# A change to a kernel

A Trainium2 kernel in raw Bass. Each change is traced through the code before it is run; then its result is given, and at the end why.

## The inputs

From the reference program:

~~~python
D_MODEL = 2048
BATCH = 1
SEQ = 256
DEPTH = 1
DEC_BATCH = 1
DEC_SEQ = 64
PAST_LEN = 256
CHUNK = 64
M_HEADS = 8
M_DK = 128
M_DV = 128
F_BIAS = 3.0
A_HEADS = 8
A_KV = 2
A_DH = 128
I_HEADS = 8
I_DH = 64
TOPK_MAX = 256
Q_BLOCK = 128
N_MEM = 256
C_HEADS = 4
C_DH = 256
N_BRANCH = 3
BRANCH_W = 1024
D_FF = 5632
CONV_W = 3
ROPE_THETA = 500000.0
ROPE_FRAC = 4
EPS = 1e-6
NEG = -1e30
IN_SPLITS = (M_HEADS * M_DK, M_HEADS * M_DK, M_HEADS * M_DV, M_HEADS * M_DV, M_HEADS, M_HEADS,
             A_HEADS * A_DH, A_KV * A_DH, A_KV * A_DH, I_HEADS * I_DH, I_DH, I_HEADS,
             C_HEADS * C_DH, N_BRANCH * D_MODEL)
IN_WIDTH = sum(IN_SPLITS)
kernel_name = "hybrid_mlstm_dsa_memxattn_convffn_step"
_drawn_inputs = setup_inputs
def setup_inputs(seed: int = 0) -> dict:
    key = jax.random.key(seed)
    ks = jax.random.split(key, 28)
    f32 = jnp.float32
    def nrm(k, shape, scale=1.0):
        return jax.random.normal(k, shape, f32) * scale
    F2 = 2 * D_FF
    return {
        "x_prompt": nrm(ks[0], (BATCH, SEQ, D_MODEL)),
        "x_sample": nrm(ks[1], (DEC_BATCH, DEC_SEQ, D_MODEL)),
        "mem_prompt": nrm(ks[2], (BATCH, N_MEM, D_MODEL)),
        "cache_dsa_k": nrm(ks[3], (DEPTH, DEC_BATCH, PAST_LEN, A_KV, A_DH)),
        "cache_dsa_v": nrm(ks[4], (DEPTH, DEC_BATCH, PAST_LEN, A_KV, A_DH)),
        "cache_dsa_kidx": nrm(ks[5], (DEPTH, DEC_BATCH, PAST_LEN, I_DH)),
        "state_mlstm_C": nrm(ks[6], (DEPTH, DEC_BATCH, M_HEADS, M_DV, M_DK), M_DK ** -0.5),
        "state_mlstm_n": nrm(ks[7], (DEPTH, DEC_BATCH, M_HEADS, M_DK), M_DK ** -0.5),
        "state_mlstm_m": nrm(ks[8], (DEPTH, DEC_BATCH, M_HEADS)),
        "state_ffn_conv": nrm(ks[9], (DEPTH, DEC_BATCH, CONV_W - 1, F2)),
        "cache_mem_k": nrm(ks[10], (DEPTH, DEC_BATCH, N_MEM, C_HEADS, C_DH)),
        "cache_mem_v": nrm(ks[11], (DEPTH, DEC_BATCH, N_MEM, C_HEADS, C_DH)),
        "g_mix": 1.0 + nrm(ks[12], (DEPTH, D_MODEL), 0.05),
        "w_in": nrm(ks[13], (DEPTH, D_MODEL, IN_WIDTH), D_MODEL ** -0.5),
        "b_igate": nrm(ks[14], (DEPTH, M_HEADS), 0.1),
        "b_fgate": F_BIAS + nrm(ks[15], (DEPTH, M_HEADS), 0.5),
        "w_branch": nrm(ks[16], (DEPTH, N_BRANCH, BRANCH_W, D_MODEL), BRANCH_W ** -0.5),
        "w_out": nrm(ks[17], (DEPTH, D_MODEL, D_MODEL), D_MODEL ** -0.5),
        "g_mem": 1.0 + nrm(ks[18], (DEPTH, D_MODEL), 0.05),
        "w_mem_kv": nrm(ks[19], (DEPTH, D_MODEL, 2 * C_HEADS * C_DH), D_MODEL ** -0.5),
        "g_ffn": 1.0 + nrm(ks[20], (DEPTH, D_MODEL), 0.05),
        "w_up": nrm(ks[21], (DEPTH, D_MODEL, F2), D_MODEL ** -0.5),
        "conv_w": nrm(ks[22], (DEPTH, CONV_W, F2), CONV_W ** -0.5),
        "conv_b": nrm(ks[23], (DEPTH, F2), 0.02),
        "w_down": nrm(ks[24], (DEPTH, D_FF, D_MODEL), D_FF ** -0.5),
        "g_final": 1.0 + nrm(ks[25], (D_MODEL,), 0.05),
    }
def setup_inputs(seed=0):
    import zlib
    import numpy as np
    out = dict(_drawn_inputs(seed))
    spreads = {}
    factors = {'conv_b': 4.487}
    for name, (base, spread) in spreads.items():
        noise = np.random.default_rng([zlib.crc32(name.encode()), seed]).standard_normal(out[name].shape)
        drawn = base * np.exp(spread * noise) if base else spread * noise
        out[name] = __import__('jax').numpy.asarray(drawn.astype(out[name].dtype))
    for name, factor in factors.items():
        out[name] = (out[name] * factor).astype(out[name].dtype)
    return out
~~~

## The kernel

This version passes the check below. Parts that the changes do not touch are left out, as marked.

~~~python
from contextlib import ExitStack, contextmanager
import numpy as np
import concourse.bass as bass
from concourse import mybir
F32 = mybir.dt.float32
F32R = mybir.dt.float32r
ACT = mybir.ActivationFunctionType
ALU = mybir.AluOpType
AX = mybir.AxisListType
ds = bass.ds
P = 128
D = 2048
TP, TS = 256, 64
T = TP + TS
# ... lines 15 to 19 left out
MH, AH, IH, CHD = 8, 8, 8, 4
NMEM = 256
FF = 5632
FT = FF // P
GROUPS = 4
GT = FT // GROUPS
# ... lines 26 to 39 left out
RING = 4
UK = 8
# ... lines 42 to 45 left out
U_Q, T_Q = U_A + MH * 8, T_A + MH * 4
U_G, T_G = U_Q + AH * 2, T_Q + AH
U_O, T_O = U_G + KT * 9, T_G + KT * 6
U_F, T_F = U_O + KT * 2, T_O + KT
# ... lines 50 to 58 stand in the diff
                                                              for n in range(4)]
KV_LAST = {j: (kind, h) for j, (kind, h, n) in enumerate(KV_UNITS) if n == 3}
# ... lines 61 to 65 left out
C_ID, C_ONE, C_TRI = 0, 128, 256
C_COS128, C_SIN128, C_COS64, C_SIN64 = (384 + n * T for n in range(4))
C_ADM = 384 + 4 * T
CW = C_ADM + KEYS
# ... lines 70 to 73 left out
def shape_tables():
# ... lines 75 to 80 left out
    for d, oc, os in ((128, C_COS128, C_SIN128), (64, C_COS64, C_SIN64)):
        r, half = d // 4, d // 8
# ... lines 83 to 93 left out
class Steps:
    def __init__(self, eng, sem):
        self.eng, self.sem, self.n, self.base = eng, sem, 0, 0
    def did(self, ins):
        ins.then_inc(self.sem, 1)
        self.n += 1
    def settle(self):
        self.eng.wait_ge(self.sem, self.base + self.n)
# ... lines 102 to 131 left out
def layer(nc, a, o):
    with ExitStack() as ctx:
        BASE = (nc.sbuf_base + 63) // 64 * 64
        END = nc.sbuf_usable_end - BASE
        R_RING = 0
        R_XN = R_RING + 3 * RING * UK * P * 4
# ... lines 138 to 140 left out
        R_K = R_BB + 2 * 8 * T * 4
        R_S = R_K + CW * 4
        R_W = R_S + 4224
        def at(name, off, shape, dt=F32):
            size = int(np.prod(shape)) * 4
            assert off + size <= END, name
            return nc.alloc_sbuf_tensor_at(name, [P] + shape, dt, offset=BASE + off)
        class Region:
            def __init__(self, off, end):
                self.off, self.end = off, end
            def __call__(self, name, shape, dt=F32):
                t = at(name, self.off, shape, dt)
                self.off += (int(np.prod(shape)) * 4 + 31) // 32 * 32
                assert self.off <= self.end, (name, self.off, self.end)
                return t
# ... lines 156 to 162 left out
        K = at("shape_consts", R_K, [CW])
        ident = K[:, C_ID:C_ID + P]
        small = Region(R_S, R_W)
        gcols = small("norm_gains", [4, KT])
        ccols = small("conv_cols", [6, 2 * FT])
# ... lines 168 to 175 stand in the diff
        mv = wc("mem_v_tokens", [CHD, 2, 256])
        minv = wc("mem_inverse_rms", [NMEM])
# ... lines 178 to 195 left out
        R_WB = R_W + 28928
# ... lines 197 to 214 left out
        xr = rb("gate_rows", [2, XW])
# ... lines 216 to 221 left out
        mrow, arow, zrow = ra("m_rows", [T]), ra("ig_minus_b", [T]), ra("zeros", [T])
        wa = Region(R_W, R_WB)
        a_buf = wa("a_features", [2, 4, T])
        DE = wa("decays", [2, XW])
        kw = wa("k_weighted", [3, P])
# ... lines 227 to 236 stand in the diff
        qs = wp("q_sample", [2, 2, TS])
        qsh = wp("q_swapped", [T])
        wq = Region(R_W, R_W + 4 * 4 * T)
# ... lines 240 to 246 stand in the diff
        mghi = wg("merged_hi", [KT, T], F32R)
        mglo = wg("merged_lo", [KT, T], F32R)
        kg = Region(R_K + C_COS128 * 4, R_S)
# ... lines 250 to 262 left out
        ybuf = wf("y", [T])
        fnv = wf("ffn_norm_var", [3, T])
# ... lines 265 to 271 stand in the diff
        def sem(name):
            return ctx.enter_context(nc.semaphore(name))
        tables_in, cache_in, gains_in, ident_in, rows_in = (sem(n) for n in ("tables_in", "cache_in", "gains_in", "identity_in",
                                                                             "rows_in"))
        mem_in, x_in = [sem(f"mem_in{n}") for n in range(4)], [sem(f"x_in{n}") for n in range(4)]
        mem_first, raw_first, hi_first, lo_first = (sem(n + "_first") for n in ("mem", "raw", "w_hi", "w_lo"))
        raw_in = [sem(f"raw_in{n}") for n in range(RING)]
        w_hi, w_lo, w_used = sem("w_hi"), sem("w_lo"), sem("w_used")
        bank_read = [sem("bank_read0"), sem("bank_read1")]
        act_own, dve_own = sem("act_own"), sem("dve_own")
        sp_passed, pool_passed, dve_passed = (sem(n) for n in ("sp_passed", "pool_passed", "dve_passed"))
# ... lines 283 to 285 left out
        sums, variances, roots = sem("sums"), sem("variances"), sem("roots")
        n_x, n_hi, n_lo = sem("norm_x"), sem("norm_hi"), sem("norm_lo")
        hT_in = sem("hT_in")
        c_kf, c_raw, c_ck, c_cv, c_mvn, c_ko, c_vo = (sem("c_" + n) for n in (
            "k_features", "k_raw", "cache_k", "cache_v", "v_tokens", "k_out", "v_out"))
        c_sc, c_nm, c_exp, c_pn, c_pt, c_pTa, c_pTd, c_pv, c_hi, c_lo = (sem("c_" + n) for n in (
            "scores", "negmax", "exp", "probs", "transposes", "pT_act", "pT_dve", "values", "hi", "lo"))
        b_vx, b_gx, b_v, b_if, b_iw, b_sw, b_rp, b_kio, b_vo = (
            sem("b_" + n) for n in ("v_transposed", "gates_transposed", "v_tokens", "if_rows",
                                    "index_w", "swapped", "roped", "k_out", "v_out"))
# ... lines 296 to 305 stand in the diff
                                    "transposes", "pT", "values", "hi", "lo"))
        m_sum, m_hi, m_lo = (sem("m_" + n) for n in ("sum", "hi", "lo"))
# ... lines 308 to 316 stand in the diff
        def kv_stored(eng):
# ... lines 318 to 321 left out
        def _(sp):
            sp.dma_start(gcols[:, :, :].rearrange("p g k -> p (g k)"), a["gain_cols"]).then_inc(gains_in, 16)
# ... lines 324 to 329 left out
            def x_chunk(n):
                sp.dma_start(xT[:, 4 * n:4 * n + 4, :].rearrange("p k t -> p (k t)"),
# ... lines 332 to 338 stand in the diff
                sp.dma_start(K[:, 0:C_FIRST], a["tables"][:, 0:C_FIRST]).then_inc(ident_in, 16)
            def tables():
                sp.dma_start(K[:, C_FIRST:CW], a["tables"][:, C_FIRST:CW]).then_inc(tables_in, 16)
            def load(pl, j, src, n=UK):
                sp.wait_ge(w_lo, pl.free(j))
                sp.sem_inc(sp_passed, 1)
                sp.dma_start(raw[:, pl.slot(j), 0:n, :].rearrange("p k c -> p (k c)"), src).then_inc(raw_in[pl.slot(j)], 16)
# ... lines 346 to 405 left out
            for u in range(3):
                sp.wait_ge(y_act, 2 * u + 2)
                sp.wait_ge(y_dve, 2 * u + 2)
                sp.dma_start(y_dst[u] if u < 2 else o["y_sample"][0], ytok[0:P if u < 2 else TS, u, :]).then_inc(y_out, 16)
            kv_stored(sp)
            sp.wait_ge(b_vo, 32)
# ... lines 412 to 418 stand in the diff
        def _(pe):
# ... lines 420 to 466 left out
            def turn(out, in_):
                return pe.transpose(out, in_, ident[0:in_.shape[0], 0:in_.shape[0]])
            def mm(out, lhsT, rhs, first=True, last=True):
                return pe.matmul(out, lhsT, rhs, start=first, stop=last)
            def square_sums(n, width):
                pe.wait_ge(t_sum, n + 1)
                total, ones = sq_sum[:, n, 0:width], K[:, C_ONE:C_ONE + P]
# ... lines 474 to 528 left out
            for t in range(9):
# ... lines 530 to 532 left out
                if t == 4:
# ... lines 534 to 536 left out
                    for u in range(3):
                        n = P if u < 2 else TS
                        last = turn(M[2][0:n, u * 32:u * 32 + 32], ifw[0:32, u * P:u * P + n])
                    last.then_inc(b_gx, 1)
                if t == 5:
# ... lines 542 to 547 stand in the diff
                    n = t - 5
# ... lines 549 to 551 left out
                    for e in range(2):
                        q = 64 * e
                        mm(M[3 + e][:, 0:P], iqT[q:q + 64, n, 0:P], ki2[q:q + 64, 0:P])
                        mm(M[3 + e][:, P:KEYS], iqT[q:q + 64, n, P:TP], ki2[q:q + 64, 0:TP]).then_inc(i_lg, 1)
# ... lines 556 to 561 left out
            def a_scores(pl, i, e):
# ... lines 563 to 565 left out
                pe.wait_ge(a_cs[e], i * 16 + 16)
# ... lines 567 to 572 left out
                for s in range(3):
                    n = P if s < 2 else TS
                    last = turn(M[1][0:n, s * P:s * P + P], v[:, s * P:s * P + n])
                last.then_inc(a_s0, 1)
# ... lines 577 to 596 stand in the diff
                tile_x(pl, t, 2 * t)
# ... lines 598 to 603 stand in the diff
                        for u in range(2):
                            turn(M[0][:, u * 256 + j * P:u * 256 + j * P + P], vraw[:, j, u * P:u * P + P])
                        last = turn(M[1][0:TS, j * P:j * P + P], vraw[:, j, TP:T])
                    last.then_inc(b_vx, 1)
            pl, before = head(0, 1), pl
            for t in range(4):
                tile_x(pl, t, 2 * t)
                if t == 0:
                    pe.wait_ge(b_v, 1)
# ... lines 613 to 618 stand in the diff
                    for t in range(4):
                        tile_x(pl, t, 2 * t)
                        if t == 0:
                            pe.wait_ge(a_lo, h)
                            pe.wait_ge(a_co, h)
# ... lines 624 to 629 stand in the diff
                if i:
# ... lines 631 to 635 left out
                mm(M[2][:, 0:SS], qs[:, i % 2, :, :].rearrange("p e t -> p (e t)"), kTs[:, j, :]).then_inc(q_sc, 1)
# ... lines 637 to 650 left out
            def q_values(i):
# ... lines 652 to 659 left out
                mm(M[4][:, 0:P], vns[0:TS, v], pTs[0:TS, 2 * P:3 * P], False, True).then_inc(q_pv, 1)
            pl, before = place(U_Q, T_Q), head(MH // 2 - 1, 1)
            for t in range(AH):
                tile_x(pl, t, 2 * t)
                if t == 0:
                    pe.wait_ge(a_lo, MH - 1)
                    pe.wait_ge(a_co, MH - 1)
                    a_scores(before, MH // 2 - 1, 1)
# ... lines 668 to 673 stand in the diff
                elif t > 4:
# ... lines 675 to 730 left out
                        multiply(pl, e, [(2 * e, yhi, ylo, 0, KD[0]), (2 * e + 1, yhi, ylo, KD[0], KD[1])], T)
# ... lines 732 to 739 stand in the diff
            last.then_inc(sums, 1)
            for n in range(12):
                u, q = n // 4, n % 4
                rows = P if u < 2 else TS
                if n < 4:
# ... lines 745 to 752 stand in the diff
        @block.scalar
        def _(act):
# ... lines 755 to 757 left out
            def split(pl, *units):
                for j in units:
# ... lines 760 to 762 left out
                    act.copy(whi[:, pl.slot(j), :, :], raw[:, pl.slot(j), :, :]).then_inc(w_hi, 1)
# ... lines 764 to 824 left out
            for j in range(U_CQ):
# ... lines 826 to 829 left out
                if kind == "v":
# ... lines 831 to 834 left out
                    act.activation(mv[:, h, 1, :], G[b][:, 256:512], ACT.Identity, scale=mnv[:, 1:2]).then_inc(bank_read[b], 1)
                    act.wait_ge(bank_read[b], pl.bank_read(2 * h + 1))
                    act.sem_inc(c_mvn, 1)
            for n in range(2 * CHD):
# ... lines 839 to 843 left out
                    read_tile(pl, T_CQ + n, U_CQ + 2 * n + 1, cq[:, h % 2, 0, :])
# ... lines 845 to 851 stand in the diff
                    if n:
                        act.wait_ge(i_acc, 6 * (n - 1) + 2 * e + 2)
                    act.activation(rlp[:, e, :], M[3 + e][:, 0:KEYS], ACT.Relu, scale=0.125).then_inc(i_relu, 1)
                for e in range(2):
# ... lines 856 to 858 left out
                    act.activation(rls[0:TS, e, :], M[(5, 0)[e]][0:TS, 0:SS], ACT.Relu, scale=0.125).then_inc(i_relu, 1)
            pl = place(U_B, T_B)
            for t in range(9):
# ... lines 862 to 872 left out
                if t == 0:
# ... lines 874 to 876 left out
                    act.activation(g_f[0:MH, :], fsh[0:MH, :], ACT.Identity, bias=gbias[0:MH, 1:2]).then_inc(act_own, 1)
                if t == 1:
                    act.wait_ge(act_own, 1)
                    act.activation(g_1[0:MH, :], g_f[0:MH, :], ACT.Abs).then_inc(act_own, 1)
                    act.wait_ge(act_own, 2)
# ... lines 882 to 887 stand in the diff
                act.wait_ge(a_dm, h + 1)
# ... lines 889 to 906 stand in the diff
                               scale=0.5).then_inc(a_hi, 1)
            def a_head(pl, h, e, lo, stored):
                for t in range(4):
                    split(pl, 2 * t, 2 * t + 1)
                    if t == 0:
                        if h is not None:
                            a_exps(h, 1 - e)
                        if lo is not None:
                            act.wait_ge(a_lo, lo)
# ... lines 916 to 918 left out
                        else:
                            act.copy(vt[:, :, P], K[:, C_ONE:C_ONE + 3])
                            act.wait_ge(b_vx, 1)
                            act.copy(vnp[:, :, :], M[0][:, :].rearrange("p (u c) -> p u c", u=2))
# ... lines 923 to 930 stand in the diff
                            a_his(h)
                        read_tile(pl, t, 7, a_buf[:, e, 3, :], func=ACT.Tanh, scale=0.5)
# ... lines 933 to 951 left out
            def q_pTs(i):
# ... lines 953 to 956 left out
                act.copy(pTs[0:TS, 2 * P:3 * P], M[5][0:TS, 2 * P:3 * P]).then_inc(q_pT, 1)
            def q_his(i):
                act.wait_ge(q_pv, i + 1)
                act.copy(bhi[1][:, 2 * i:2 * i + 2, 0:TP], M[3][:, :].rearrange("p (e t) -> p e t", e=2))
                act.copy(bhi[1][:, 2 * i:2 * i + 2, TP:T], M[4][:, 0:P].rearrange("p (e t) -> p e t", e=2)).then_inc(q_hi, 1)
            pl = place(U_Q, T_Q)
            act.wait_ge(b_kio, 48)
            for t in range(AH):
                i, e, b = t // 2, t % 2, pl.bank(t)
# ... lines 966 to 973 stand in the diff
                act.copy(qp[:, i % 2, e, :], G[b][:, 0:TP])
                act.copy(qs[:, i % 2, e, :], G[b][:, TP:T]).then_inc(bank_read[b], 1)
# ... lines 976 to 983 stand in the diff
                elif i > 1:
# ... lines 985 to 1013 left out
            with act.Fori(0, KT // 2) as i:
                pl = place(U_O, T_O, i, 4, 2)
                for e in range(2):
                    split(pl, 2 * e, 2 * e + 1)
                    square(pl, e, i * 2 + e, i * 2 + (e + 1))
                    act.activation(xhi[:, i * 2 + e, :], hT[:, i * 2 + e, :], ACT.Identity,
                                   scale=gcols[:, 2, ds(i * 2 + e, 1)]).then_inc(h_hi, 1)
# ... lines 1021 to 1047 left out
            for g in range(GROUPS):
# ... lines 1049 to 1052 left out
                u0, t0 = U_F + g * UF_G + 4 * GT, T_F + g * TF_G + 2 * GT
# ... lines 1054 to 1068 left out
            for e in range(2):
                h_tail(pl, e, KT - 2 + e)
# ... lines 1071 to 1078 stand in the diff
                rows = P if u < 2 else TS
                act.wait_ge(y_T, n + 1)
                act.activation(ytok[0:rows, u, q * 4 * P:(q + 1) * 4 * P], M[n % 4][0:rows, :], ACT.Identity,
                               scale=fnv[0:rows, 2, u:u + 1]).then_inc(y_act, 1)
        @block.vector
        def _(dve):
# ... lines 1085 to 1145 left out
            def x_scaled(q):
                if q >= 2:
                    dve.wait_ge(n_lo, q - 1)
                for k in (2 * q, 2 * q + 1):
                    last = dve.scalar_tensor_tensor(xsc[:, q % 2, k % 2, :], xT[:, k, :], gcols[:, 0, k:k + 1], inv[:, :],
# ... lines 1151 to 1196 left out
            for j in range(U_CQ):
# ... lines 1198 to 1201 left out
                if kind == "k":
# ... lines 1203 to 1208 left out
                    else:
                        for e in range(2):
                            last = dve.tensor_tensor(kf[:, h, e, :], G[b][:, e * NMEM:e * NMEM + NMEM], minv[:, :], ALU.mult)
# ... lines 1212 to 1214 left out
            for n in range(2 * CHD):
# ... lines 1216 to 1219 left out
                        dve.wait_ge(c_sc, h - 1)
                    read_tile(pl, T_CQ + n, U_CQ + 2 * n + 1, cq[:, h % 2, 1, :])
# ... lines 1222 to 1228 stand in the diff
                own.did(dve.scalar_tensor_tensor(lf[0:MH, :], g_f[0:MH, :], 0.0, g_1[0:MH, :], ALU.min, ALU.subtract))
                own.settle()
                own.did(dve.tensor_tensor_scan(mrow[0:MH, 0:TP], lf[0:MH, 0:TP], g_i[0:MH, 0:TP], 0.0, ALU.add, ALU.max))
# ... lines 1232 to 1239 left out
            def a_rows():
                for half, x, t0, t1 in parts:
                    last = dve.tensor_tensor(arow[0:MH, t0:t0 + CH], g_i[0:MH, t0:t0 + CH], xr[0:MH, half, x:x + CH],
# ... lines 1243 to 1247 left out
                for half in range(2):
                    own.did(dve.scalar_tensor_tensor(xr[0:MH, half, X_I:XW], xr[0:MH, 0, X_4:X_E], mcol[0:MH, 0:1],
                                                     mrow[0:MH, TP:T], ALU.add, ALU.subtract))
                own.settle()
# ... lines 1252 to 1260 stand in the diff
                for e in range(2):
                    h = 2 * n + e
                    dve.wait_ge(i_relu, 4 * n + e + 1)
                    for u, keys in enumerate((slice(0, P), slice(P, KEYS))):
# ... lines 1265 to 1267 left out
                        else:
                            dve.wait_ge(i_acc, 6 * n + 2 * e + u - (1 if e else 3))
                            dve.scalar_tensor_tensor(score[u], rlp[:, e, keys], w, score[u],
                                                     ALU.mult, ALU.add).then_inc(i_acc, 1)
# ... lines 1272 to 1342 left out
            def a_mask(i, e):
# ... lines 1344 to 1347 left out
                dve.tensor_tensor(DE[0:TS, e, X_4:X_E], DE[0:TS, e, X_4:X_E], tri[0:TS, 0:TS], ALU.add).then_inc(a_dm, 1)
            def a_decay(h, e):
                dve.wait_ge(a_s0, h + 1)
                dve.wait_ge(a_De, h + 1)
                dve.tensor_tensor(SD[:, 0:KEYS], M[2][:, 0:KEYS], DE[:, e, 0:KEYS], ALU.mult)
                dve.tensor_tensor(SD[0:TS, KEYS:X_E], M[2][0:TS, KEYS:X_E], DE[0:TS, e, X_4:X_E], ALU.mult)
                for s in range(3):
                    n, c = (P if s < 2 else TS), (X_2 - 1, X_4 - 1, X_E - 1)[s]
                    dve.tensor_scalar(kw[0:n, s, :], M[0][0:n, s * P:s * P + P], DE[0:n, e, c:c + 1], None, ALU.mult)
# ... lines 1357 to 1377 stand in the diff
                   .then_inc(a_lo, 1)
            def a_head(pl, i, h, e, rounds, stored):
                before = None if isinstance(h, int) and h == 0 else h - 1
                for t in range(4):
# ... lines 1382 to 1388 left out
                    if t == 2:
                        a_mask(i, e)
# ... lines 1391 to 1396 stand in the diff
            def head(i, e):
# ... lines 1398 to 1436 left out
            def q_los(i):
                dve.wait_ge(q_hi, i + 1)
                lo, hi = blo[1][:, 2 * i:2 * i + 2, :], f32(bhi[1][:, 2 * i:2 * i + 2, :])
# ... lines 1440 to 1443 left out
            for t in range(AH):
# ... lines 1445 to 1453 left out
                if t == 1:
# ... lines 1455 to 1460 stand in the diff
                    q_probs(i - 1)
                    if i > 1:
                        q_los(i - 2)
            def merge_tiles(i, stages):
                pl = place(U_G, T_G, i, 36, 24)
                for n in range(4):
# ... lines 1467 to 1471 left out
                    for m, b in enumerate(BRANCHES):
# ... lines 1473 to 1483 left out
                        if m:
                            add = dve.tensor_tensor(acc[:, :], acc[:, :], gtmp[:, :], ALU.add)
# ... lines 1486 to 1562 left out
            for g in range(GROUPS):
# ... lines 1564 to 1567 left out
                u0, t0 = U_F + g * UF_G + 4 * GT, T_F + g * TF_G + 2 * GT
# ... lines 1569 to 1612 left out
        def _(pool):
            def wait(s_, value):
                pool.wait_ge(s_, value)
                pool.sem_inc(pool_passed, 1)
# ... lines 1617 to 1656 left out
            def rope(n, swapped, parts, cos, sin, done):
                own = 2 * n + 2
                pool.tensor_tensor(swapped, swapped, sin, ALU.mult).then_inc(r_own, 1)
                for x, lo, hi in parts:
                    last = pool.tensor_tensor(x, x, cos[:, lo:hi], ALU.mult)
                last.then_inc(r_own, 1)
                pool.wait_ge(r_own, own)
                for x, lo, hi in parts:
                    last = pool.tensor_tensor(x, x, swapped[:, lo:hi], ALU.add)
# ... lines 1666 to 1673 left out
            pool.dma_start(o["p_m"][0].rearrange("o h -> h o"), mrow[0:MH, TP - 1:TP]).then_inc(g_mo, 16)
            pool.dma_start(o["s_m"][0].rearrange("o h -> h o"), mrow[0:MH, T - 1:T]).then_inc(g_mo, 16)
# ... lines 1676 to 1682 left out
            def a_load(h, e):
# ... lines 1684 to 1695 stand in the diff
                a_load(e, e)
            pool.wait_ge(b_v, 1)
            store(o["p_v"][0, 0].rearrange("t j d -> t (j d)"), o["s_v"][0, 0].rearrange("t j d -> t (j d)"),
                  vnp[:, :, :], vns[0:TS, :], b_vo)
            pool.wait_ge(b_rp, 7)
            pool.dma_start(o["p_k"], kTp[:, :, :]).then_inc(b_kio, 16)
            pool.dma_start(o["s_k"], kTs[:, :, PAST:SS]).then_inc(b_kio, 16)
# ... lines 1703 to 1715 left out
            pool.wait_ge(u_tok, 1)
# ... lines 1717 to 1729 stand in the diff
def row_tiles(w):
    k, n = w.shape[0] // P, w.shape[1]
    return w.reshape(k, P, n).transpose(1, 0, 2).reshape(P, k * n)
def lay_out(x):
# ... lines 1734 to 1746 left out
    tokens = np.concatenate([x["x_prompt"][0], x["x_sample"][0]])
    gains = np.stack([x["g_mix"][0], x["g_mem"][0], x["g_ffn"][0], x["g_final"]])
    conv = np.concatenate([x["conv_w"][0], x["conv_b"], x["state_ffn_conv"][0, 0]])
    return {
# ... lines 1751 to 1755 left out
        "w_up": column_tiles(x["w_up"][0], [c + n * P for n in range(FT) for c in (0, FF)]),
        "w_down": np.stack([row_tiles(w_down[g * GT * P:(g + 1) * GT * P, n * P:n * P + P])
                            for g in range(GROUPS) for n in range(KT)]),
# ... lines 1759 to 1779 stand in the diff
    nc = bacc.Bacc("TRN2", target_bir_lowering=False, num_devices=1)
    arrays, a, o = {}, {}, {}
    for name, x in lay_out({n: np.asarray(x) for n, x in inputs.items()}).items():
# ... lines 1783 to 1788 left out
    return tuple(np.ascontiguousarray(x) for x in returned({n: r.results[0][f"out_{n}"] for n in OUTS}))
~~~

## The check

Each version is built for the chip and then run in the instruction-level simulator with its race detector on. The run must end, and the outputs must be finite and agree with the reference within bounds. A version can fail by a data race, a semaphore race, a deadlock, NaN or inf, wrong values, a read of memory that it has not written, or a refusal by the build. The simulator fills memory that was never written with NaN and refuses most reads of bytes that still belong to an earlier tile.

## Change 1, to the kernel above

~~~diff
--- before.py
+++ after.py
@@ -50,9 +50,10 @@
 UF_G, TF_G = GT * 4 + KT * 2, GT * 2 + KT
 UNITS = U_F + GROUPS * UF_G
 T_END = T_F + GROUPS * TF_G
+X_ROWS = (P, P, TS)
 KEYS = P + TP
 X_0, X_2, X_4, X_E = 0, TP, KEYS, KEYS + CH
-X_I = X_E + T
+X_I = X_E
 XW = X_I + CH
 BRANCHES = (0, 2, 1)
 KV_UNITS = [(kind, 0, n) for n in range(4) for kind in "kv"] + [(kind, h, n) for h in range(1, CHD) for kind in "kv"
@@ -168,8 +169,7 @@
         ustate = small("u_last", [4, 2 * FT])
         gbias = small("if_bias", [2])
         mcol = small("m_state_col", [1])
-        nout = small("n_out", [2, MH])
-        nst = small("n_state", [MH])
+        ecol = small("exp_minus_m_cols", [3, MH])
         WE = END
         wc = Region(R_W, WE)
         kf = wc("mem_k_features", [CHD, 2, NMEM])
@@ -227,10 +227,9 @@
         vt = wa("v_tokens", [3, P + 4])
         SD = wa("scores_decayed", [KEYS + CH])
         qi = wa("q_inter", [CH])
-        nrep = wa("n_state_columns", [P])
-        cs = wa("C_state_T", [2, P])
-        co = wa("C_out_T", [2, P])
-        den, hn, ga = wa("denominator", [T]), wa("h_tokens", [T]), wa("h_gated", [T])
+        cs = wa("C_state_T", [2, P + 4])
+        co = wa("C_out_T", [2, P + 4])
+        den, hn, ga = wa("denominator", [8]), wa("h_tokens", [3, P]), wa("h_gated", [T])
         top8 = wb("top8", [3, 8])
         wp = Region(wb.off, WE)
         qp = wp("q_prompt", [2, 2, TP])
@@ -240,7 +239,7 @@
         pp = wq("probs_prompt", [2, KEYS])
         ps = wq("probs_sample", [SS])
         q_st = wq("q_stats", [3, 5])
-        wt = Region(R_W + 2 * 4 * 4 * T, R_W + 2 * 4 * 4 * T + 2 * 4 * XW)
+        wt = Region(R_W + 2 * 4 * 4 * T, R_W + 2 * 4 * 4 * T + 4 * (2 * KEYS + 3 * P))
         pTp = wt("probsT_prompt", [2, KEYS])
         pTs = wt("probsT_sample", [3 * P])
         wg = Region(R_W, WE)
@@ -265,7 +264,6 @@
         hg = at("h_scaled", R_BA, [KT, T])
         ytok = at("y_tokens", R_XN, [3, D])
         cvo = at("conv_out", R_XN + 3 * D * 4, [4, P])
-        nrow2 = at("n_out_rows", R_XN + 3 * D * 4 + 4 * P * 4, [2 * P])
         gates = nc.dram_tensor("gate_scratch", (MH, 2, XW), F32, kind="Internal").ap()
         psum = [ctx.enter_context(nc.psum_tensor(f"bank{n}", [P, 512], F32)) for n in range(8)]
         G, M = psum[0:2], psum[2:8]
@@ -296,10 +294,10 @@
         i_lg, i_relu, i_acc = (sem("i_" + n) for n in ("logits", "relu", "score"))
         g_0, g_f8, g_l, g_a, g_X, g_xo, g_mo = (sem("g_" + n) for n in ("zeros", "f_rows", "ln", "ig_minus_b", "rows",
                                                                          "rows_out", "m_out"))
-        a_dm, a_De, a_s0, a_vn, a_sd, a_s1, a_ab, a_co, a_ga, a_hi, a_lo, a_out, a_n = (
-            sem("a_" + n) for n in ("masked", "decays", "scores", "v_tokens", "decayed",
-                                    "values", "den_abs", "C_prompt", "gated", "hi", "lo", "C_out",
-                                    "n_out"))
+        a_dm, a_De, a_s0, a_vn, a_sd, a_tok, a_s1, a_dn, a_hn, a_hT, a_co, a_cn, a_ga, a_hi, a_lo, a_out = (
+            sem("a_" + n) for n in ("masked", "decays", "scores", "v_tokens", "decayed", "values", "states", "denominators",
+                                    "h_tokens", "h_turned", "C_prompt", "C_sample", "gated", "hi", "lo", "C_out"))
+        g_e = sem("g_exp_minus_m")
         a_de, a_cs = ([sem(f"a_{n}{e}") for e in range(2)] for n in ("rows_in", "state_in"))
         r_own, q_sw, q_rope, q_sc, q_nm, q_exp, q_pn, q_pt, q_pT, q_pv, q_hi, q_lo = (
             sem("q_" + n) for n in ("rotating", "swapped", "roped", "scores", "negmax", "exp", "probs",
@@ -308,9 +306,8 @@
         f_us, f_ext, f_c0, f_conv, f_th, f_y, f_hi, f_lo, f_rms = (
             sem("f_" + n) for n in ("state", "ext", "tap2", "conv", "tanh", "y", "hi", "lo", "rms"))
         h_sq, h_sum, h_hi, h_lo, h_g = (sem("h_" + n) for n in ("square", "square_sum", "hi", "lo", "scaled"))
-        y_T, y_act, y_dve, y_out, u_T, u_tok, u_out, n_T, n_tok = (
-            sem(n) for n in ("y_transposed", "y_tokens_act", "y_tokens_dve", "y_out", "u_transposed", "u_tokens", "u_out",
-                             "n_transposed", "n_tokens"))
+        y_T, y_act, y_dve, y_out, u_T, u_tok, u_out = (
+            sem(n) for n in ("y_transposed", "y_tokens_act", "y_tokens_dve", "y_out", "u_transposed", "u_tokens", "u_out"))
         KD = (UK, GT - UK)
         def v_units(w, slot):
             return w[:, slot, :, :].rearrange("p (k two) c -> p k (two c)", two=2)
@@ -332,7 +329,6 @@
                              a["xT"][:, n * 4 * T:(n + 1) * 4 * T]).then_inc(x_in[n], 16)
             def columns():
                 sp.dma_start(ccols[:, :, :].rearrange("p j f -> p (j f)"), a["conv_cols"]).then_inc(rows_in, 16)
-                sp.dma_start(nst[:, :], a["n_state_cols"]).then_inc(rows_in, 16)
                 sp.dma_start(mcol[0:MH, :], a["m_state_col"]).then_inc(rows_in, 16)
                 sp.dma_start(gbias[0:MH, :], a["if_bias"]).then_inc(rows_in, 16)
             def identity():
@@ -412,7 +408,6 @@
             sp.wait_ge(b_kio, 48)
             sp.wait_ge(g_mo, 32)
             sp.wait_ge(a_out, 32 * MH)
-            sp.wait_ge(a_n, 32)
             sp.wait_ge(u_out, 32)
             sp.wait_ge(y_out, 48)
         @block.tensor
@@ -542,6 +537,7 @@
                     pe.wait_ge(g_a, 1)
                     for u in range(3):
                         n = P if u < 2 else TS
+                        turn(M[1][0:n, 32 + u * MH:32 + u * MH + MH], mrow[0:MH, u * P:u * P + n])
                         last = turn(M[1][0:n, u * MH:u * MH + MH], arow[0:MH, u * P:u * P + n])
                     last.then_inc(b_gx, 1)
                 if t >= 5:
@@ -577,20 +573,22 @@
             def a_values(h, e):
                 pe.wait_ge(a_sd, h + 1)
                 pe.wait_ge(a_vn, h + 1)
-                def tokens(out, lhs, state):
-                    mm(out[:, 0:TP], lhs[0], SD[:, 0:TP], True, False)
-                    mm(out[:, P:TP], lhs[1], SD[:, TP:KEYS], False, True)
-                    mm(out[:, TP:T], lhs[2], SD[0:TS, KEYS:KEYS + TS], True, False)
-                    return mm(out[:, TP:T], state, qi[:, :], False, True)
-                ones = K[:, C_ONE:C_ONE + P]
-                tokens(M[5], (ones, ones, ones[0:TS, :]), nrep[:, :])
-                v = (vt[:, 0, 0:P], vt[:, 1, 0:P], vt[0:TS, 2, 0:P])
-                v1 = (vt[:, 0, 0:P + 1], vt[:, 1, 0:P + 1], vt[0:TS, 2, 0:P + 1])
+                v = (vt[:, 0, 0:P + 1], vt[:, 1, 0:P + 1], vt[0:TS, 2, 0:P + 1])
                 w = (kw[:, 0, :], kw[:, 1, :], kw[0:TS, 2, :])
-                tokens(M[4], v, cs[:, e, :])
-                mm(M[3][:, 0:P + 1], w[0], v1[0], True, False)
-                mm(M[3][:, 0:P + 1], w[1], v1[1], False, True)
-                mm(M[3][:, P + 1:2 * P + 2], w[2], v1[2]).then_inc(a_s1, 1)
+                out = [M[4][0:X_ROWS[u], u * (P + 1):(u + 1) * (P + 1)] for u in range(3)]
+                mm(out[0], SD[:, 0:P], v[0])
+                mm(out[1], SD[:, P:TP], v[0], True, False)
+                mm(out[1], SD[:, TP:KEYS], v[1], False, True)
+                mm(out[2], SD[0:TS, KEYS:KEYS + TS], v[2], True, False)
+                mm(out[2], qi[:, :], cs[:, e, 0:P + 1], False, True).then_inc(a_tok, 1)
+                mm(M[3][:, 0:P + 1], w[0], v[0], True, False)
+                mm(M[3][:, 0:P + 1], w[1], v[1], False, True)
+                mm(M[3][:, P + 1:2 * P + 2], w[2], v[2]).then_inc(a_s1, 1)
+            def a_turn(h):
+                pe.wait_ge(a_hn, h + 1)
+                for u in range(3):
+                    last = turn(M[5][:, u * P:u * P + X_ROWS[u]], hn[0:X_ROWS[u], u, :])
+                last.then_inc(a_hT, 1)
             plb = pl
             pl = head(0, 0)
             for t in range(4):
@@ -598,6 +596,7 @@
                 if t == 0:
                     pe.wait_ge(i_relu, 16)
                     pe.wait_ge(b_iw, 2)
+                    pe.wait_ge(g_e, 1)
                     for n in (7, 8):
                         pe.wait_ge(bank_read[plb.bank(n)], plb.bank_read(n))
                     for j in range(2):
@@ -613,6 +612,8 @@
                     a_scores(before, 0, 0)
                 if t == 1:
                     a_values(0, 0)
+                if t == 2:
+                    a_turn(0)
             for i in range(1, MH // 2):
                 for e in range(2):
                     pl, before, h = head(i, e), head(i if e else i - 1, 1 - e), i * 2 + (e - 1)
@@ -624,6 +625,8 @@
                             a_scores(before, i if e else i - 1, 1 - e)
                         if t == 1:
                             a_values(h, 1 - e)
+                        if t == 2:
+                            a_turn(h)
             def q_scores(i):
                 j = i // 2
                 pe.wait_ge(q_rope, 2 * i + 2)
@@ -668,6 +671,8 @@
                 elif t == 1:
                     a_values(MH - 1, 1)
                 elif t % 2 == 0:
+                    if t == 2:
+                        a_turn(MH - 1)
                     if t > 2:
                         q_probsT(t // 2 - 2)
                     q_scores(t // 2 - 1)
@@ -732,8 +737,6 @@
             for j in range(4):
                 last = turn(M[1][0:2 * FT, j * P:j * P + P], ustate[:, j, :])
             last.then_inc(u_T, 1)
-            turn(M[2][0:MH, 0:P], nout[:, 0, :])
-            turn(M[2][0:MH, P:2 * P], nout[:, 1, :]).then_inc(n_T, 1)
             pe.wait_ge(h_sum, 2 * KT + 2)
             for u in range(3):
                 last = mm(M[5][:, u:u + 1], hacc[:, u * P:u * P + P], K[:, C_ONE:C_ONE + 1])
@@ -745,8 +748,6 @@
                     pe.wait_ge(h_g, 4 * q + 4)
                 else:
                     pe.wait_ge(y_dve if n % 2 else y_act, (n - 4) // 2 + 1)
-                if n == 0:
-                    pe.wait_ge(n_tok, 1)
                 for k in range(4):
                     last = turn(M[n % 4][0:rows, k * P:k * P + P], hg[:, 4 * q + k, u * P:u * P + rows])
                 last.then_inc(y_T, 1)
@@ -845,7 +846,7 @@
                 for name, h in C_SLOTS.get(n, ()):
                     stages[name](h)
             act.wait_ge(tables_in, 16)
-            act.wait_ge(rows_in, 64)
+            act.wait_ge(rows_in, 48)
             def relus(n):
                 for e in range(2):
                     act.wait_ge(i_lg, 4 * n + e + 1)
@@ -882,6 +883,10 @@
                     act.activation(g_1[0:MH, :], g_1[0:MH, :], ACT.Exp, scale=-1.0).then_inc(act_own, 1)
                     act.wait_ge(act_own, 3)
                     act.activation(g_1[0:MH, :], g_1[0:MH, :], ACT.Ln, bias=1.0).then_inc(g_l, 1)
+                if t == 7:
+                    act.wait_ge(b_iw, 2)
+                    act.activation(ecol[:, 0:2, :], M[1][:, 32:32 + 2 * MH].rearrange("p (u c) -> p u c", u=2), ACT.Exp, scale=-1.0)
+                    act.activation(ecol[0:TS, 2, :], M[1][0:TS, 32 + 2 * MH:32 + 3 * MH], ACT.Exp, scale=-1.0).then_inc(g_e, 1)
                 if t >= 5:
                     relus(t - 5)
             def a_exps(h, e):
@@ -889,18 +894,22 @@
                 act.activation(DE[:, e, 0:X_2], DE[:, e, 0:X_2], ACT.Exp, bias=acol[:, 0, ds(h, 1)])
                 act.activation(DE[:, e, X_2:X_4], DE[:, e, X_2:X_4], ACT.Exp, bias=acol[:, 1, ds(h, 1)])
                 act.activation(DE[0:TS, e, X_4:X_E], DE[0:TS, e, X_4:X_E], ACT.Exp, bias=acol[0:TS, 2, ds(h, 1)])
-                act.activation(DE[:, e, X_E:XW], DE[:, e, X_E:XW], ACT.Exp).then_inc(a_De, 1)
+                act.activation(DE[:, e, X_I:XW], DE[:, e, X_I:XW], ACT.Exp).then_inc(a_De, 1)
             def a_tokens(h):
                 act.wait_ge(a_s0, h + 1)
                 act.copy(vt[:, 0:2, 0:P], M[1][:, 0:2 * P].rearrange("p (s v) -> p s v", s=2))
-                act.copy(vt[0:TS, 2, 0:P], M[1][0:TS, 2 * P:3 * P])
-                act.activation(nrep[:, :], K[:, C_ONE:C_ONE + P], ACT.Identity, scale=nst[:, ds(h, 1)]).then_inc(a_vn, 1)
-            def a_dens(h, stored):
+                act.copy(vt[0:TS, 2, 0:P], M[1][0:TS, 2 * P:3 * P]).then_inc(a_vn, 1)
+            def a_states(h, stored):
                 act.wait_ge(a_s1, h + 1)
-                act.activation(den[:, :], M[5][:, 0:T], ACT.Abs).then_inc(a_ab, 1)
                 if stored is not None:
                     act.wait_ge(a_out, stored)
-                act.copy(co[:, 0, :], M[3][:, 0:P]).then_inc(a_co, 1)
+                act.copy(co[:, 0, 0:P + 1], M[3][:, 0:P + 1]).then_inc(a_co, 1)
+            def a_tokens_scaled(h):
+                act.wait_ge(a_dn, h + 1)
+                for u in range(3):
+                    r = X_ROWS[u]
+                    last = act.activation(hn[0:r, u, :], M[4][0:r, u * (P + 1):u * (P + 1) + P], ACT.Identity, scale=den[0:r, 4 + u:5 + u])
+                last.then_inc(a_hn, 1)
             def a_his(h):
                 act.wait_ge(a_ga, h + 1)
                 act.activation(bhi[0][:, ds(h, 1), :].rearrange("p o t -> p (o t)"), ga[:, :], ACT.Copy,
@@ -923,8 +932,10 @@
                             act.copy(vns[0:TS, :], M[1][0:TS, 0:256]).then_inc(b_v, 1)
                     if t == 1:
                         if h is not None:
-                            a_dens(h, stored)
+                            a_states(h, stored)
                     if t == 2:
+                        if h is not None:
+                            a_tokens_scaled(h)
                         read_tile(pl, t, 5, a_buf[:, e, 2, :])
                     if t == 3:
                         if h is not None:
@@ -966,8 +977,6 @@
                 split(pl, 2 * t, 2 * t + 1)
                 if t == 0:
                     a_exps(MH - 1, 1)
-                if t == 2:
-                    a_his(MH - 1)
                 act.wait_ge(w_used, pl.through(2 * t + 1))
                 if i >= 2:
                     act.wait_ge(q_sc, i - 1)
@@ -976,8 +985,11 @@
                 if t == 0:
                     a_tokens(MH - 1)
                 elif t == 1:
-                    a_dens(MH - 1, 32 * (MH - 1))
+                    a_states(MH - 1, 32 * (MH - 1))
+                    a_tokens_scaled(MH - 1)
                 elif e == 0:
+                    if t == 2:
+                        a_his(MH - 1)
                     if i > 1:
                         q_pTs(i - 2)
                     q_exps(i - 1)
@@ -1071,8 +1083,6 @@
             root(4, 3, fnv)
             act.wait_ge(u_T, 1)
             act.copy(cvo[0:2 * FT, :, :], M[1][0:2 * FT, :].rearrange("p (j c) -> p j c", j=4)).then_inc(u_tok, 1)
-            act.wait_ge(n_T, 1)
-            act.copy(nrow2[0:MH, :], M[2][0:MH, 0:2 * P]).then_inc(n_tok, 1)
             act.wait_ge(f_rms, 2)
             for n in range(0, 12, 2):
                 u, q = n // 4, n % 4
@@ -1222,7 +1232,7 @@
                 for name, h in C_SLOTS.get(n, ()):
                     stages[name](h)
             dve.wait_ge(tables_in, 16)
-            dve.wait_ge(rows_in, 64)
+            dve.wait_ge(rows_in, 48)
             def m_rows():
                 dve.wait_ge(g_l, 1)
                 dve.wait_ge(g_0, 1)
@@ -1252,9 +1262,7 @@
             def x_rows():
                 for half, x, t0, t1 in parts:
                     y = xr[0:MH, half, x:x + t1 - t0]
-                    dve.tensor_tensor(y, y, mrow[0:MH, t0:t1], ALU.subtract)
-                for half in range(2):
-                    last = dve.tensor_scalar(xr[0:MH, half, X_E:X_I], mrow[0:MH, :], -1.0, None, ALU.mult)
+                    last = dve.tensor_tensor(y, y, mrow[0:MH, t0:t1], ALU.subtract)
                 last.then_inc(g_X, 1)
             score = [msk[0:P, 0:P], msk[0:P, P:KEYS], msk[0:TS, KEYS:KEYS + SS]]
             def accs(n):
@@ -1357,21 +1365,26 @@
                 dve.tensor_tensor(qi[:, :], a_buf[:, e, 0, TP:T], DE[:, e, X_I:XW], ALU.mult).then_inc(a_sd, 1)
             def a_combine(h, e, stored):
                 dec = DE[:, e, XW - 1:XW]
+                dve.wait_ge(a_tok, h + 1)
+                d = M[4][:, 0:2 * P + 2].rearrange("p (u c) -> p u c", u=2)[:, :, P:P + 1].rearrange("p u o -> p (u o)")
+                d2 = M[4][0:TS, 3 * P + 2:3 * P + 3]
+                dve.scalar_tensor_tensor(den[:, 0:2], d, -1.0, ecol[:, 0:2, ds(h, 1)].rearrange("p u o -> p (u o)"), ALU.mult, ALU.max)
+                own.did(dve.scalar_tensor_tensor(den[0:TS, 2:3], d2, -1.0, ecol[0:TS, 2, ds(h, 1)], ALU.mult, ALU.max))
+                own.settle()
+                dve.tensor_tensor(den[:, 0:2], den[:, 0:2], d, ALU.max)
+                own.did(dve.tensor_tensor(den[0:TS, 2:3], den[0:TS, 2:3], d2, ALU.max))
+                own.settle()
+                dve.reciprocal(den[:, 4:6], den[:, 0:2])
+                dve.reciprocal(den[0:TS, 6:7], den[0:TS, 2:3]).then_inc(a_dn, 1)
                 dve.wait_ge(a_s1, h + 1)
                 dve.wait_ge(a_co, h + 1)
                 if stored is not None:
                     dve.wait_ge(a_out, stored)
-                dve.scalar_tensor_tensor(co[:, 1, :], cs[:, e, :], dec, M[3][:, P + 1:2 * P + 1], ALU.mult, ALU.add)
-                dve.tensor_copy(nout[:, 0, ds(h, 1)], M[3][:, P:P + 1])
-                dve.scalar_tensor_tensor(nout[:, 1, ds(h, 1)], nst[:, ds(h, 1)], dec, M[3][:, 2 * P + 1:2 * P + 2], ALU.mult, ALU.add)
-                dve.wait_ge(a_ab, h + 1)
-                own.did(dve.tensor_tensor(den[:, :], den[:, :], DE[:, e, X_E:X_I], ALU.max))
-                own.settle()
-                own.did(dve.reciprocal(den[:, :], den[:, :]))
-                own.settle()
-                own.did(dve.tensor_tensor(hn[:, :], M[4][:, 0:T], den[:, :], ALU.mult))
-                own.settle()
-                dve.scalar_tensor_tensor(ga[:, :], a_buf[:, e, 3, :], 1.0, hn[:, :], ALU.add, ALU.mult).then_inc(a_ga, 1)
+                dve.scalar_tensor_tensor(co[:, 1, 0:P + 1], cs[:, e, 0:P + 1], dec, M[3][:, P + 1:2 * P + 2], ALU.mult, ALU.add)\
+                   .then_inc(a_cn, 1)
+            def a_gated(h, e):
+                dve.wait_ge(a_hT, h + 1)
+                dve.scalar_tensor_tensor(ga[:, :], a_buf[:, e, 3, :], 1.0, M[5][:, 0:T], ALU.add, ALU.mult).then_inc(a_ga, 1)
             def a_los(h):
                 dve.wait_ge(a_hi, h + 1)
                 dve.scalar_tensor_tensor(blo[0][:, h, :], ga[:, :], 0.5, f32(bhi[0][:, h, :]), ALU.mult, ALU.subtract)\
@@ -1391,6 +1404,7 @@
                         if before is not None:
                             a_combine(before, 1 - e, stored)
                     if t == 3 and before is not None:
+                        a_gated(before, 1 - e)
                         a_los(before)
                     if rounds[t]:
                         select(*rounds[t])
@@ -1455,6 +1469,7 @@
                     a_combine(MH - 1, 1, 32 * (MH - 1))
                 if t >= 2 and e == 0:
                     if t == 2:
+                        a_gated(MH - 1, 1)
                         a_los(MH - 1)
                     q_masked(i - 1)
                 if t >= 2 and e:
@@ -1684,12 +1699,13 @@
                 for half in range(2):
                     pool.dma_start(DE[half * 64:half * 64 + 64, e, :],
                                    gates[ds(h, 1), half, :].broadcast_to([64, XW])).then_inc(a_de[e], 16)
-                pool.dma_start(cs[:, e, :], a["C_state_T"][h]).then_inc(a_cs[e], 16)
+                pool.dma_start(cs[:, e, 0:P + 1], a["C_state_T"][h]).then_inc(a_cs[e], 16)
             def a_store(h):
                 wait(a_co, h + 1)
-                wait(a_ga, h + 1)
-                pool.dma_start(o["p_C"][h], co[:, 0, :]).then_inc(a_out, 16)
-                pool.dma_start(o["s_C"][h], co[:, 1, :]).then_inc(a_out, 16)
+                wait(a_cn, h + 1)
+                wait(a_tok, h + 1)
+                pool.dma_start(o["p_C"][h], co[:, 0, 0:P + 1]).then_inc(a_out, 16)
+                pool.dma_start(o["s_C"][h], co[:, 1, 0:P + 1]).then_inc(a_out, 16)
             kv_stored(pool)
             pool.wait_ge(g_xo, 16)
             for e in range(2):
@@ -1717,13 +1733,10 @@
             for n, name in enumerate(("p_conv", "s_conv")):
                 pool.dma_start(o[name][0, 0].rearrange("j (f p) -> f j p", p=P),
                                cvo[0:2 * FT, 2 * n:2 * n + 2, :]).then_inc(u_out, 16)
-            pool.wait_ge(n_tok, 1)
-            for n, name in enumerate(("p_n", "s_n")):
-                pool.dma_start(o[name][0, 0], nrow2[0:MH, n * P:(n + 1) * P]).then_inc(a_n, 16)
 OUTS = {"y_prompt": (1, TP, D), "y_sample": (1, TS, D), "p_k": (P, 2, TP), "p_v": (1, 1, TP, 2, 128), "kidx": (64, T),
-        "p_C": (MH, 128, 128), "p_n": (1, 1, MH, 128), "p_m": (1, 1, MH), "p_conv": (1, 1, 2, 2 * FF),
+        "p_C": (MH, P, P + 1), "p_m": (1, 1, MH), "p_conv": (1, 1, 2, 2 * FF),
         "p_mem_k": (CHD, P, 2 * NMEM), "p_mem_v": (CHD, P, 2 * 256), "s_k": (P, 2, TS), "s_v": (1, 1, TS, 2, 128),
-        "s_C": (MH, 128, 128), "s_n": (1, 1, MH, 128), "s_m": (1, 1, MH), "s_conv": (1, 1, 2, 2 * FF)}
+        "s_C": (MH, P, P + 1), "s_m": (1, 1, MH), "s_conv": (1, 1, 2, 2 * FF)}
 def column_tiles(w, starts):
     x = np.stack([w[:, c:c + P] for c in starts]).reshape(len(starts), 2, UK, P, P)
     return x.transpose(0, 1, 3, 2, 4).reshape(2 * len(starts), P, UK * P)
@@ -1759,21 +1772,21 @@
         "xT": row_tiles(tokens.T), "memT": row_tiles(x["mem_prompt"][0].T),
         "gain_cols": gains.reshape(4, KT, P).transpose(2, 0, 1).reshape(P, 4 * KT),
         "conv_cols": conv.reshape(6, 2 * FT, P).transpose(2, 0, 1).reshape(P, 12 * FT),
-        "n_state_cols": x["state_mlstm_n"][0, 0].T, "m_state_col": x["state_mlstm_m"][0].T,
+        "m_state_col": x["state_mlstm_m"][0].T,
         "if_bias": np.stack([x["b_igate"][0], x["b_fgate"][0]], axis=1),
         "cache_mem_kT": x["cache_mem_k"][0, 0].reshape(NMEM, CHD, 2, P).transpose(1, 3, 2, 0).reshape(CHD, P, 2 * NMEM),
         "cache_mem_v": x["cache_mem_v"][0, 0].reshape(2, P, CHD, 256).transpose(2, 1, 0, 3).reshape(CHD, P, 512),
         "cache_dsa_kT": x["cache_dsa_k"][0, 0].transpose(2, 1, 0), "cache_dsa_v": x["cache_dsa_v"],
-        "cache_dsa_kidxT": x["cache_dsa_kidx"][0, 0].T, "C_state_T": x["state_mlstm_C"][0, 0].transpose(0, 2, 1),
+        "cache_dsa_kidxT": x["cache_dsa_kidx"][0, 0].T, "C_state_T": np.concatenate([x["state_mlstm_C"][0, 0].transpose(0, 2, 1), x["state_mlstm_n"][0, 0][:, :, None]], axis=2),
         "tables": shape_tables()}
 def returned(r):
     k = {n: r[n].transpose(2, 1, 0)[None, None] for n in ("p_k", "s_k")}
-    c = {n: r[n].transpose(0, 2, 1)[None, None] for n in ("p_C", "s_C")}
+    c = {n: r[n][:, :, 0:P].transpose(0, 2, 1)[None, None] for n in ("p_C", "s_C")}
     ki = r["kidx"].T
     mem_k = r["p_mem_k"].reshape(CHD, P, 2, NMEM).transpose(3, 0, 2, 1).reshape(1, 1, NMEM, CHD, 256)
     mem_v = r["p_mem_v"].reshape(CHD, P, 2, 256).transpose(2, 1, 0, 3).reshape(1, 1, NMEM, CHD, 256)
-    return (r["y_prompt"], r["y_sample"], k["p_k"], r["p_v"], ki[None, None, 0:TP], c["p_C"], r["p_n"], r["p_m"], r["p_conv"],
-            mem_k, mem_v, k["s_k"], r["s_v"], ki[None, None, TP:T], c["s_C"], r["s_n"], r["s_m"], r["s_conv"])
+    return (r["y_prompt"], r["y_sample"], k["p_k"], r["p_v"], ki[None, None, 0:TP], c["p_C"], r["p_C"][None, None, :, :, P], r["p_m"], r["p_conv"],
+            mem_k, mem_v, k["s_k"], r["s_v"], ki[None, None, TP:T], c["s_C"], r["s_C"][None, None, :, :, P], r["s_m"], r["s_conv"])
 def kernel(**inputs):
     import concourse.bacc as bacc
     from concourse.bass_utils import run_bass_kernel_spmd
~~~

### Trace

1. Hunks in the diff's order.
 - `X_ROWS`; `X_I = X_E`, so XW = 448+64 = 512 (was 832).
 - `nout`, `nst` go and `ecol` [3,8] comes. `nrep` goes, `cs`/`co` become [2,132], `den` [8], `hn` [3,128].
 - `wt` limit becomes 4*(768+384) = 4608. `nrow2` goes.
 - Semaphores: a_tok, a_dn, a_hn, a_hT, a_cn, g_e come; a_ab, a_n, n_T, n_tok go.
 - SP: one row load fewer, `rows_in` 64 to 48, `a_n` wait gone.
 - PE: mrow turned into M[1] columns 32..55; `a_values` puts tokens on partitions in M[4]; `a_turn` writes M[5]; `g_e` wait; n_out turns on M[2] and the `n_tok` wait removed.
 - ACT: ecol exps, `a_states`, `a_tokens_scaled`, moved `a_his`; `nrow2` copy gone.
 - DVE: `x_rows`, `a_combine`, `a_gated`.
 - Pool: `a_load`/`a_store` widths and waits; n stores gone. Host layouts match the widths.

2. Space. ecol takes 96 B, and nout+nst were 64+32 = 96, so `small` is unchanged. wa: 10240 + 4096 + 1536 + 1600 (1584 padded) + 1792 + 256 + 1056 + 1056 + 32 + 1536 + 1280 = 24480 for the printed tiles, below 28928.

3. Does `wt` now overlap live data? It covers 10240..14848: DE (to 14336) and the first 512 bytes of kw. The first pTs write is `q_pTs(0)` at ACT t=4. It follows the probability transposes, which need `q_probs(0)` on DVE at t=3, after `a_combine(7)` at t=1. kw is read by PE before a_s1, and ACT waits for that in `a_states` at t=1. Ordered.

4. ecol. PE turns mrow[0:8, u*128..] into M[1] columns 32+8u, partitions 0..n. ACT views 32..47 as u=2, and 48..55 on 64 rows, so all read elements are written. ACT reads after `b_iw` 2, and PE's next M[1] write (vraw) now waits `g_e` 1. DVE reads ecol after a_tok, which PE raises after passing g_e. Whether DVE raises b_iw 2 without needing ACT's later relus lies in left-out lines.

5. `a_values` arithmetic. out[u] occupies columns 129u..129u+128, the last ending at 387, within the bank. out[0]: SD[:,0:128] with v0. out[1]: SD[:,128:256] with v0 plus SD[:,256:384] with v1. out[2]: SD[0:64,384:448] with v2 plus qi with cs[:,e,0:129]. Each group ends before the next opens in M[4], so a later start clears no bits still needed; the Trainium skill's PSUM page warns only about groups open together. Column 128 carries the row sum through vt's ones, and q·n through the state column. The value matches the old denominator.

6. Denominator. max(-d, e^-m), then max with d, equals max(|d|, e^-m). Each DVE instruction has one PSUM input. `own.settle()` stands between dependent steps, and the reciprocals go to columns 4..6, which ACT reads as `4+u`. DVE's M[4] reads precede a_dn and ACT reads after it, so no collision. The view with a trailing size-1 dimension at stride 129 needs the builder to merge it; the printed lines do not show that code. `own.did` falls from three to two per head; how `own.base` is set per loop trip is left out.

7. Could the head loop deadlock? At t=2 ACT splits, then waits a_dn. DVE's combine at t=2 needs a_tok and a_s1 (PE t=1) and a_co (ACT t=1). PE then runs `a_turn` at t=2 after a_hn. DVE at t=3 waits a_hT, and ACT's `a_his` waits a_ga. The chain moves forward. For h=7: ACT scales at t=1, PE turns at t=2, and ACT has split and copied before `a_his`. No cycle appears.

8. Reuse. `a_turn(h)` waits a_hn, so `a_values(h+1)` cannot overwrite M[4] early. The turn for h+1 into M[5] needs a dn from DVE after `a_gated(h)`. hn and den are rewritten only after a_tok(h+1), later in PE order than `a_turn(h)`. DE and cs are reloaded after a_cn and a_tok. co is stored after a_co and a_cn, and its rewrite waits a_out. These close.

9. Removed waits at the tail. Old PE code at n=0 had `pe.wait_ge(n_tok, 1)`. The old ACT order was: wait u_T, copy M[1] to cvo with u_tok, wait n_T, copy M[2] with n_tok. So n_tok covered the M[2] read and also the earlier M[1] read. The new code has neither. M[2] no longer needs protection, but M[1] still holds the transposed ustate.

10. What now orders PE's next M[1] write after `act.copy(cvo[0:2 * FT, :, :], M[1]...)`? PE runs the ustate turns (u_T), waits `h_sum`, makes the M[5] sums (sums), then the y loop. n=0 waits h_g 4 and writes M[0]. n=1 has q=1, waits only h_g 8, and writes `M[n % 4]` = M[1]. For n<4 the y_act/y_dve branch is not taken. No printed PE line waits u_tok; the printed u_tok wait is Pool's.

11. Could h_g 8 stand in for u_tok? hg is "h_scaled", with 16 column tiles. n=3 needs h_g 16, and n=1 only the first eight. The inverse rms is applied later, in `scale=fnv[...]`, so hg need not wait for root. ACT's last `h_tail(pl, e, KT - 2 + e)` comes before `root(4, 3, fnv)`, and the M[1] copy comes after root. The producer line of h_g is left out, but nothing printed ties its eighth increment to the cvo copy.

12. Timing. ACT's `root(4, 3, fnv)` presumably needs the variance of the sums PE has just made. While that passes through DVE and ACT, PE has four transposes in M[0] and then starts M[1]. The overwrite is therefore likely to come before or during the copy. The PSUM page also makes a PE write beside an ACT read of one bank × quadrant a collision; the copy reads partitions 0..87 and the transposes write 0..127. p_conv and s_conv could also be wrong.

13. Weighing. The mLSTM rewrite closes wherever it is printed. The unseen own.base, view merging and b_iw placement remain minor doubts. The lost n_tok wait leaves the M[1] read by ACT and the M[1] write by PE unordered. The race detector should report this as a data race before any output comparison.

Verdict before the run: it fails with a data race (chance of passing: 8 in 100).

### Result

The version failed with a data race.

~~~text
PsumBankConflict: PSUM bank conflict (core 0): Activation READ(bank3) and the earlier PE WRITE(bank3) both use PSUM bank 3, partitions 0-31, and nothing orders them: the earlier instruction is PE instruction #14455 and engine Activation is only synchronized with PE instructions through #14447.
Prior Instruction I-10856 :  PE Matmult out=[dt.float32@bank3_set+384:[[512, 128], [1, 128]]] in=[dt.float32@shape_consts_60_set:[[2048, 128], [1, 128]], dt.float32@h_scaled_148_set+2240:[[5120, 128], [1, 128]]] start_tensor_calc=True stop_tensor_calc=True is_transpose=True tile_size=(128, 128) tile_position=(0, 0)  update:S[y_transposed]++1
Current Instruction I-13315 : ACT TensorCopy wait:S[u_transposed]>=1 out=[dt.float32@conv_out_150_set:[[512, 88], [1, 512]]] in=[dt.float32@bank3_set:[[512, 88], [1, 512]]]  update:S[u_tokens]++1
~~~

## Trying a fix

Steps 9 and 10 found this. Bank3 is `M[1]`: ACT's `cvo` copy, waiting on u_transposed, follows PE only through #14447, while PE transpose #14455 already writes columns 96..223 from h_scaled. PE needs `u_tok` where `n_tok` was awaited, before the y loop's first transpose.

~~~diff
--- before.py
+++ after.py
@@ -745,4 +745,6 @@
                 u, q = n // 4, n % 4
                 rows = P if u < 2 else TS
+                if n == 0:
+                    pe.wait_ge(u_tok, 1)
                 if n < 4:
                     pe.wait_ge(h_g, 4 * q + 4)
~~~

`u_tok` is raised by the copy itself, so every y transpose follows the `M[1]` read. ACT needs only `u_T` and the sums for it, both issued by PE before the loop, so no cycle should arise. The wait stands where `n_tok` stood and keeps PE ordered after ACT's earlier work as well. The run had already passed the mLSTM part without a race. What remains is a wrong value in the new denominators or outputs, which a race could have hidden. Chance of passing: 90 in 100.

The patched version passed the check.

The run confirms that the wait closes the race and that outputs pass; the patched version was not run on a chip. The cause's "columns 96..223" is false: 384 counts elements, so the write covers columns 384..511. The forecast's "ACT needs only `u_T` and the sums" is a guess at left-out lines. The patch cures the fault, keeping the change. The try's "stands where `n_tok` stood" is off by one line: the new wait comes just before the `h_g` wait and the old one came just after it, but both precede the first transpose. The `M[0]` turns at n=0 also wait, as they did before change 1, although the copy does not read `M[0]`.

## Why change 1 failed

Before change 1, `pe.wait_ge(n_tok, 1)` protected `M[1]`: ACT raised `n_tok` after the `cvo` copy, on its in-order queue. The rule, that accesses by two engines to one bank and the same partitions must be ordered, comes from the message. The Trainium skill's PSUM page says the hardware does not arbitrate, so on a chip `p_conv` and `s_conv` could take transposed `hg` values, or a collision could raise an error (not run).

The trace in hindsight. The verdict before the run was right. Steps 9 and 10 decided it.

Step 6's "Each DVE instruction has one PSUM input" is false, since the two `dve.reciprocal` calls read only `den` in SBUF, so they have none; at most one holds. Step 5's 387 is the exclusive end of the last slice: by its own 129u+128 the last column is 386, and the tiles fit the bank either way.

Step 12's guess that `root` depends on the sums still rests on left-out lines. So did parts of steps 4, 6 and 11: the `b_iw` raise, `own.base`, the builder's view merging and the `h_g` producer. The patched version adds only the one wait, so the first three doubts did not fail this check.

To carry over. When a removed copy takes its semaphore wait with it, list every earlier access on that engine's in-order queue that the wait also covered, and check that each is still ordered, directly or through other waits, before the next access that conflicts with it.
